# A change to a kernel

A Trainium2 kernel in Tile for eight cores. Each change is traced through the code before it is run; then its result is given, and at the end why.

## The inputs

From the reference program:

~~~python
D_MODEL = 2048
BATCH = 1
SEQ = 1024
DEPTH = 1
GRID_W = 64
NA_HEADS = 8
NA_HEAD_DIM = 128
NA_WIDTH = NA_HEADS * NA_HEAD_DIM
NA_MAX_ROWS = 8
NA_COLS = 16
SG_GROUPS = 8
SG_GROUP_DIM = 128
SG_WIDTH = SG_GROUPS * SG_GROUP_DIM
SG_CHUNK = 128
SPLIT_WIDTHS = (NA_WIDTH, NA_WIDTH, NA_WIDTH, NA_WIDTH, SG_WIDTH, SG_WIDTH, SG_WIDTH, D_MODEL, D_MODEL)
N_IN = sum(SPLIT_WIDTHS)
SPLIT_POINTS = tuple(int(s) for s in np.cumsum(SPLIT_WIDTHS)[:-1])
RMS_EPS = 1e-6
LN_EPS = 1e-5
kernel_name = "hybrid_natten_gmlp_encoder"
_first_inputs = setup_float32
_narrow_inputs = setup_float32
_drawn_inputs = setup_float32
def setup_float32(seed: int = 0) -> dict:
    key = jax.random.key(0)
    ks = jax.random.split(key, 14)
    f32 = jnp.float32
    n = lambda k, shape: jax.random.normal(k, shape, f32)
    return {
        "x": n(ks[0], (BATCH, SEQ, D_MODEL)),
        "pre_norm_g": 1.0 + 0.02 * n(ks[1], (DEPTH, D_MODEL)),
        "post_norm_g": 1.0 + 0.02 * n(ks[2], (DEPTH, D_MODEL)),
        "w_in": n(ks[3], (DEPTH, D_MODEL, N_IN)) * D_MODEL ** -0.5,
        "na_rpb": 0.1 * n(ks[4], (DEPTH, NA_HEADS, 2 * NA_MAX_ROWS - 1, 2 * NA_COLS - 1)),
        "sg_ln_g": 1.0 + 0.02 * n(ks[5], (DEPTH, SG_WIDTH)),
        "sg_ln_b": 0.02 * n(ks[6], (DEPTH, SG_WIDTH)),
        "sg_w": n(ks[7], (DEPTH, SG_GROUPS, SG_CHUNK, SG_CHUNK)) * SG_CHUNK ** -0.5,
        "sg_b": 1.0 + 0.02 * n(ks[8], (DEPTH, SG_GROUPS, SG_CHUNK)),
        "w_proj_a": n(ks[9], (DEPTH, NA_WIDTH, D_MODEL)) * NA_WIDTH ** -0.5,
        "w_proj_b": n(ks[10], (DEPTH, SG_WIDTH, D_MODEL)) * SG_WIDTH ** -0.5,
        "w_out": n(ks[11], (DEPTH, D_MODEL, D_MODEL)) * D_MODEL ** -0.5,
    }
def setup_float32(seed=0):
    import zlib
    import numpy as np
    out = dict(_first_inputs(seed))
    spreads = {}
    factors = {'post_norm_g': 31.014,
     'na_rpb': 107.651,
     'sg_ln_g': 95.514,
     'sg_ln_b': 92.795,
     'sg_b': 109.005,
     'w_proj_a': 3.451}
    for name, (base, spread) in spreads.items():
        noise = np.random.default_rng([zlib.crc32(name.encode()), seed]).standard_normal(out[name].shape)
        drawn = base * np.exp(spread * noise) if base else spread * noise
        out[name] = __import__('jax').numpy.asarray(drawn.astype(out[name].dtype))
    for name, factor in factors.items():
        out[name] = (out[name] * factor).astype(out[name].dtype)
    return out
def setup_float32(seed=0):
    out = dict(_narrow_inputs(seed))
    wider = {'post_norm_g': 3.11, 'sg_ln_g': 4.63, 'sg_ln_b': 4.63, 'sg_b': 4.63}
    for name, times in wider.items():
        mean = out[name].mean()
        out[name] = (mean + times * (out[name] - mean)).astype(out[name].dtype)
    return out
def setup_float32(seed=0):
    import zlib
    import numpy as np
    out = dict(_drawn_inputs(seed))
    spreads = {}
    factors = {}
    for name, (base, spread) in spreads.items():
        noise = np.random.default_rng([zlib.crc32(name.encode()), seed]).standard_normal(out[name].shape)
        drawn = base * np.exp(spread * noise) if base else spread * noise
        out[name] = __import__('jax').numpy.asarray(drawn.astype(out[name].dtype))
    for name, factor in factors.items():
        out[name] = (out[name] * factor).astype(out[name].dtype)
    return out
def setup_inputs():
    return {k: jnp.asarray(v).astype(jnp.bfloat16) for k, v in setup_float32(0).items()}
~~~

## The kernel

This version passes the check below. Lines that stand in the diff are not repeated here, as marked.

~~~python
from concourse import bass, mybir
F32 = mybir.dt.float32
BF = mybir.dt.bfloat16
ALU = mybir.AluOpType
ACT = mybir.ActivationFunctionType
AX = mybir.AxisListType
GROUPS = [list(range(8))]
NEG = -1.0e30
ALL8 = ("core_a", "core_b", "hbm")
def input_shard_spec():
    return {
        "post_norm_g": (None, ALL8),
        "na_rpb": (None, ALL8, None, None),
        "sg_ln_g": (None, ALL8),
        "sg_ln_b": (None, ALL8),
        "sg_w": (None, ALL8, None, None),
        "sg_b": (None, ALL8, None),
        "w_proj_a": (None, None, ALL8),
        "w_proj_b": (None, None, ALL8),
        "w_out": (None, None, ALL8),
    }
def kernel(tc, ins, outs):
    nc = tc.nc
    V, S, P, T, D = nc.vector, nc.scalar, nc.gpsimd, nc.tensor, nc.sync
    out = outs[0][0]
    x = ins["x"][0]
    w_in = ins["w_in"][0]
    pid = D.partition_id()
    from contextlib import ExitStack
    with ExitStack() as es:
        cst = es.enter_context(tc.sbuf_pool(name="cst", bufs=1))
# ... lines 32 to 154 stand in the diff
            vsf = act.tile([128, 8, 128], F32, name="vsf", tag="vsf")
            stl = act.tile([128, 8, 6], F32, name="stl")
            with tc.psum_pool(name="ps1", bufs=1, reuse_waits="tile") as ps1:
# ... lines 158 to 186 stand in the diff
                rows = w_in[512 * p:512 * p + 512, :]
                for i, s in enumerate((3, 6, 4)):
                    D.dma_start(
                        out=w[:, :, i, :],
                        in_=rows[:, bass.ds(pid * 128 + 1024 * s, 128)].rearrange("(k p) n -> p k n", p=128),
                    )
                wz.append(w)
            wpa = wts.tile([128, 8, 256], BF, name="wpa")
            D.dma_start(out=wpa[:], in_=ins["w_proj_a"][0].rearrange("(k p) n -> p k n", p=128))
            wpb = wts.tile([128, 8, 256], BF, name="wpb")
            D.dma_start(out=wpb[:], in_=ins["w_proj_b"][0].rearrange("(k p) n -> p k n", p=128))
            ps2 = es.enter_context(tc.psum_pool(name="ps2", bufs=1, reuse_waits="tile"))
            def acc_tile():
# ... lines 200 to 226 stand in the diff
                         start=True, stop=True)
                if nb == 5:
                    T.matmul(sp[:, 512:640], lhsT=qT[:, 128 * j:128 * j + 128],
                             rhs=kT[:, 128 * k0 + 512:128 * k0 + 640], start=True, stop=True)
                sb = act.tile([128, 640], F32, name="sb", tag="sb", bufs=2)
                mx = act.tile([128, 4], F32, name="mx", tag="mx", bufs=2)
                V.tensor_tensor_reduce(out=sb[:, 0:n], in0=sp[:, 0:n], in1=tab.rearrange("p a b -> p (a b)"),
                                       scale=1.0, scalar=-3.0e38, op0=ALU.add, op1=ALU.max,
                                       accum_out=mx[:, 0:1])
                V.tensor_scalar(mx[:, 1:2], mx[:, 0:1], -1.0, None, ALU.mult)
                pr = act.tile([128, 640], BF, name="pr", tag="pr", bufs=2)
                S.activation(pr[:, 0:n], sb[:, 0:n], ACT.Exp, bias=mx[:, 1:2], accum_out=mx[:, 2:3])
                V.reciprocal(mx[:, 3:4], mx[:, 2:3])
                pn = act.tile([128, 640], BF, name="pn", tag="pn", bufs=2)
                V.tensor_scalar(pn[:, 0:n], pr[:, 0:n], mx[:, 3:4], None, ALU.mult)
                pt = ps2.tile([128, 640], BF, name="pt")
                for b in range(nb):
                    T.transpose(pt[:, 128 * b:128 * b + 128], pn[:, 128 * b:128 * b + 128], ident[:])
                ptb = act.tile([128, 640], BF, name="ptb", tag="ptb", bufs=2)
                S.copy(ptb[:, 0:n], pt[:, 0:n])
                return k0, nb, ptb
            zas = [proj_in(wz, 0, 1, h) for h in range(2)]
            for h in range(2):
                silu2(z2a, zas[h], h)
            for h in range(2):
                op = ps2.tile([128, 512], F32, name="op")
                for jj in range(4):
                    k0, nb, ptb = attention(4 * h + jj)
# ... lines 255 to 261 stand in the diff
            for t in range(8):
                tmp = act.tile([128, 8, 6], F32, name="tmp", tag="tmp", bufs=2)
# ... lines 264 to 278 stand in the diff
                V.scalar_tensor_tensor(uz[:, c], us[h][:], 0.5, z2b[:, c], ALU.mult, ALU.mult)
            for h in range(2):
                c = slice(512 * h, 512 * h + 512)
                gps = ps2.tile([128, 4, 128], F32, name="op", tag="op")
                for t in range(4):
                    T.matmul(gps[:, t, :], lhsT=vn[:, 4 * h + t, :], rhs=wT[:], start=True, stop=True)
# ... lines 285 to 291 stand in the diff
            for p in range(4):
                w = wts.tile([128, 4, 512], BF, name=f"wg_{p}", tag=f"w1_{p}")
                rows = w_in[512 * p:512 * p + 512, :]
                for i in range(2):
                    D.dma_start(
                        out=w[:, :, 256 * i:256 * i + 256],
                        in_=rows[:, bass.ds(pid * 256 + 7168 + 2048 * i, 256)].rearrange("(k p) n -> p k n", p=128),
                    )
                wg.append(w)
            sig = {}
            for h in range(2):
                sg4 = act.tile([128, 4, 512], BF, name=f"sig{h}", tag="z2a" if h == 0 else "vsf")
# ... lines 304 to 310 stand in the diff
            for p in range(4):
                w = wts.tile([128, 4, 256], BF, name=f"wo_{p}", tag=f"wz_{p}")
                D.dma_start(out=w[:], in_=ins["w_out"][0][512 * p:512 * p + 512, :].rearrange("(k p) n -> p k n", p=128))
                wo.append(w)
        mg = [[shr.tile([128, 8, 512], BF, name=f"mg{h}{b}", tag=f"hm{2 * h + b}") for b in range(2)] for h in range(2)]
        og = [shr.tile([128, 8, 129], F32, name=f"og{n}") for n in range(8)]
        shared2 = [mg[h][b][:] for h in range(2) for b in range(2)] + [t[:] for t in og]
        with tc.collective(replica_groups=GROUPS, shared_outs=shared2, sems=12) as cc:
            sem = list(cc.sems)
# ... lines 320 to 362 stand in the diff
~~~

## The check

Each version is built for the chip and then run in the instruction-level simulator with its race detector on. The run must end, and the outputs must be finite and agree with the reference within bounds. A version can fail by a data race, a semaphore race, a deadlock, NaN or inf, wrong values, a read of memory that it has not written, or a refusal by the build. The simulator fills memory that was never written with NaN and refuses most reads of bytes that still belong to an earlier tile. Tile gives a tile its slot at its first write; tiles of one tag take their slots in the order in which the code first writes them, while other ready work may be reordered; a deadlock over slots is found when the kernel is built. The race detector takes semaphore waits and drains, with what follows from them, as order. Queue order serves between TensorE's matmuls and transposes, except in the row-tile case below; on another engine it does not order a compute instruction's write after an earlier compute instruction's read, whatever the distance. It also counts as data races, when nothing orders them, two engines on one PSUM bank and 32-partition quadrant, reads included; two matmuls from different row tiles of one tiling mode into one bank and quadrant; and two Pool instructions in which different Q7 cores both read or both write the same 16 partitions, the cores being counted from each operand's start partition. A wait on an engine's compute instruction covers its earlier compute instructions. Most reads of SBUF or PSUM bytes last written under another tensor's name are refused, padding included.

## Change 1, to the kernel above

~~~diff
--- before.py
+++ after.py
@@ -32,123 +32,137 @@
         wts = es.enter_context(tc.sbuf_pool(name="wts", bufs=1))
         act = es.enter_context(tc.sbuf_pool(name="act", bufs=1))
         shr = es.enter_context(tc.sbuf_pool(name="shr", bufs=1))
-        xo = act.tile([128, 2048], BF, name="xo", tag="xr", bufs=2)
-        D.dma_start(out=xo[:, 0:1024], in_=x[bass.ds(pid * 128, 128), 0:1024])
-        D.dma_start(out=xo[:, 1024:2048], in_=x[bass.ds(pid * 128, 128), 1024:2048])
-        st = cst.tile([128, 128], BF, name="st")
-        V.memset(st[:], 0.0)
-        S.dma_start(out=st[0:16, :], in_=ins["pre_norm_g"][0].rearrange("(a b) -> a b", b=128))
-        P.dma_start(out=st[16:17, :], in_=ins["sg_ln_g"][:, :])
-        P.dma_start(out=st[32:47, 0:31], in_=ins["na_rpb"][0, 0])
-        P.dma_start(out=st[32:47, 32:63], in_=ins["na_rpb"][0, 0])
-        w1 = []
-        for p in range(4):
-            w = wts.tile([128, 4, 4, 128], BF, name=f"w1_{p}", tag=f"w1_{p}")
-            rows = w_in[512 * p:512 * p + 512, :]
-            for s in range(3):
-                D.dma_start(
-                    out=w[:, :, s, :],
-                    in_=rows[:, bass.ds(pid * 128 + 1024 * s, 128)].rearrange("(k p) n -> p k n", p=128),
-                )
-            D.dma_start(
-                out=w[:, :, 3, :],
-                in_=rows[:, bass.ds(pid * 128 + 5120, 128)].rearrange("(k p) n -> p k n", p=128),
-            )
-            w1.append(w)
-        ident = cst.tile([128, 128], BF, name="ident")
-        P.memset(ident[:], 0.0)
-        P.affine_select(out=ident[:], in_=ident[:], pattern=[[-1, 128]], compare_op=ALU.not_equal,
-                        fill=1.0, base=0, channel_multiplier=1)
-        oh = cst.tile([128, 192], BF, name="oh")
-        P.memset(oh[:], 0.0)
-        P.affine_select(out=oh[0:32, :], in_=oh[0:32, :], pattern=[[1, 192]],
-                        compare_op=ALU.not_equal, fill=1.0, base=-78, channel_multiplier=1)
-        P.affine_select(out=oh[32:64, :], in_=oh[32:64, :], pattern=[[1, 192]],
-                        compare_op=ALU.not_equal, fill=1.0, base=-142, channel_multiplier=1)
-        msk = cst.tile([128, 64], F32, name="msk")
-        P.memset(msk[:], 0.0)
-        for h in range(2):
-            r = slice(64 * h, 64 * h + 64)
-            P.affine_select(out=msk[r, 0:48], in_=msk[r, 0:48], pattern=[[1, 48]], compare_op=ALU.is_ge,
-                            fill=NEG, base=8, channel_multiplier=-1)
-            P.affine_select(out=msk[r, 16:64], in_=msk[r, 16:64], pattern=[[-1, 48]], compare_op=ALU.is_ge,
-                            fill=NEG, base=7 - 16, channel_multiplier=1)
-        mhalf = cst.tile([128, 8], F32, name="mhalf")
-        P.memset(mhalf[:], -0.5)
-        ones = cst.tile([1, 128], BF, name="ones")
-        P.memset(ones[:], 1.0)
-        wsg = cst.tile([128, 128], BF, name="wsg")
-        P.dma_start(out=wsg[:], in_=ins["sg_w"][0, 0])
-        bb = cst.tile([128, 128], BF, name="bb")
-        P.dma_start(out=bb[:], in_=ins["sg_ln_b"][0].partition_broadcast(128))
-        bsg = cst.tile([1, 128], BF, name="bsg")
-        P.dma_start(out=bsg[:], in_=ins["sg_b"][0])
-        pg = cst.tile([128, 256], BF, name="pg")
-        P.dma_start(out=pg[:], in_=ins["post_norm_g"][0].partition_broadcast(128))
-        hT = [shr.tile([128, 8, 512], BF, name=f"hT{p}", tag=f"hm{p}") for p in range(4)]
+        hT = [shr.tile([128, 4096], BF, name=f"hT{p}", tag=f"hm{p}") for p in range(4)]
+        rsr = shr.tile([128, 8, 129], F32, name="rsr")
         sta = shr.tile([128, 8, 8, 6], F32, name="sta")
         ya = [shr.tile([128, 8, 512], BF, name=f"ya{h}") for h in range(2)]
         yb = [shr.tile([128, 8, 512], BF, name=f"yb{h}") for h in range(2)]
-        gT = cst.tile([128, 17], F32, name="gT")
-        rpT = cst.tile([128, 16], BF, name="rpT")
-        V.memset(rpT[:], 0.0)
-        G = cst.tile([128, 16, 64], F32, name="G")
-        Gi = cst.tile([128, 10, 64], F32, name="Gi")
-        wT = cst.tile([128, 128], BF, name="wT")
-        Tc = cst.tile([128, 128], F32, name="Tc")
-        shared1 = [t[:] for t in hT] + [sta[:]] + [t[:] for t in ya + yb]
-        with tc.collective(replica_groups=GROUPS, shared_outs=shared1, sems=9) as cc:
+        def hblk(k, t0, n):
+            if k < 4:
+                v = hT[0][:, 2048 * (k // 2):2048 * (k // 2) + 2048].rearrange("p (r f) -> p r f", r=8)
+                return v[:, t0:t0 + n, 128 * (k % 2):128 * (k % 2) + 128]
+            v = hT[k // 4][:].rearrange("p (r f) -> p r f", r=8)
+            return v[:, t0:t0 + n, 128 * (k % 4):128 * (k % 4) + 128]
+        shared1 = [t[:] for t in hT] + [rsr[:], sta[:]] + [t[:] for t in ya + yb]
+        scr = nc.dram_tensor("rpb_rows", [66, 465], BF)
+        with tc.collective(replica_groups=GROUPS, shared_outs=shared1, sems=11) as cc:
             sem = list(cc.sems)
             def gather(dst, src, i, pat):
                 inc = cc.remote_dma_broadcast_einops(dst, src, remote_sem=sem[i], repeat=pat)
                 cc.wait_inc(sem[i], inc, acquire=[dst])
-            with tc.psum_pool(name="ps0", bufs=1) as ps0:
-                stp = ps0.tile([128, 128], BF, name="stp")
-                T.transpose(stp[:], st[:], ident[:])
-                S.copy(gT[:], stp[:, 0:17])
-                V.tensor_copy(rpT[0:32, 0:15], stp[0:32, 32:47])
-                V.tensor_copy(rpT[32:64, 1:16], stp[32:64, 32:47])
+            PIECES = [(0, 2), (2, 2), (4, 4), (8, 4), (12, 4)]
+            with tc.psum_pool(name="ps0", bufs=1) as ps0, tc.manual_schedule():
+                st = cst.tile([16, 128], BF, name="st")
+                S.dma_start(out=st[:], in_=ins["pre_norm_g"][0].rearrange("(a b) -> a b", b=128))
+                xo = act.tile([128, 2048], BF, name="xo", tag="xr", bufs=2)
+                for a, b in ((0, 512), (512, 1024), (1024, 2048)):
+                    D.dma_start(out=xo[:, a:b], in_=x[bass.ds(pid * 128, 128), a:b])
+                w1 = [wts.tile([128, 4, 4, 128], BF, name=f"w1_{p}", tag=f"w1_{p}") for p in range(4)]
+                def load_w1(k0, n):
+                    rows = w_in[128 * k0:128 * (k0 + n), :]
+                    for i, sp_ in enumerate((0, 1, 2, 5)):
+                        D.dma_start(
+                            out=w1[k0 // 4][:, k0 % 4:k0 % 4 + n, i, :],
+                            in_=rows[:, bass.ds(pid * 128 + 1024 * sp_, 128)].rearrange("(k p) n -> p k n", p=128),
+                        )
+                load_w1(0, 2)
+                ident = cst.tile([128, 128], BF, name="ident")
+                P.memset(ident[:], 0.0)
+                P.affine_select(out=ident[:], in_=ident[:], pattern=[[-1, 128]], compare_op=ALU.not_equal,
+                                fill=1.0, base=0, channel_multiplier=1)
+                zero = cst.tile([128, 512], BF, name="zero", tag="zero")
+                V.memset(zero[:], 0.0)
+                ones = cst.tile([128, 128], BF, name="ones")
+                V.memset(ones[:], 1.0)
+                eps = cst.tile([128, 1], F32, name="eps")
+                V.memset(eps[:], 1e-6)
+                mhalf = cst.tile([128, 8], F32, name="mhalf")
+                V.memset(mhalf[:], -0.5)
+                gT = cst.tile([128, 17], F32, name="gT")
+                wT = cst.tile([128, 128], BF, name="wT")
+                Tc = cst.tile([128, 128], F32, name="Tc")
+                warm = ps0.tile([128, 512], F32, name="warm")
+                def spin(n):
+                    for _ in range(n):
+                        T.matmul(warm[:], lhsT=zero[:, 0:128], rhs=zero[:], start=True, stop=True)
+                spin(3)
+                stp = ps0.tile([128, 16], BF, name="stp")
+                T.transpose(stp[:], st[:], ident[0:16, 0:16])
+                V.tensor_copy(gT[:, 0:16], stp[:])
+                for i, (k0, n) in enumerate(PIECES):
+                    tp = ps0.tile([128, 4, 128], BF, name="tp", bufs=2)
+                    for b in range(n):
+                        T.transpose(tp[:, b, :], xo[:, 128 * (k0 + b):128 * (k0 + b) + 128], ident[:])
+                    h_ = act.tile([128, n, 128], BF, name=f"hs{i}", tag=f"hs{i}")
+                    V.tensor_tensor(h_[:], tp[:, 0:n, :], gT[:, k0:k0 + n].unsqueeze(2).to_broadcast([128, n, 128]),
+                                    ALU.mult)
+                    dst = hT[0][:, 2048 * i:2048 * i + 2048] if i < 2 else hT[i - 1][:]
+                    gather(dst.rearrange("p (r f) -> p r f", r=8), h_[:].rearrange("p a b -> p (a b)"), i,
+                           "R p f -> S p R f")
+                    if i < 4:
+                        nk, nn = PIECES[i + 1]
+                        P.memset(w1[nk // 4][0:1, nk % 4:nk % 4 + 1, :, 0:1], 0.0)
+                        load_w1(nk, nn)
                 sq = act.tile([128, 2048], BF, name="sq", tag="ot", bufs=2)
-                ss = act.tile([128, 2], F32, name="ss")
-                S.activation(sq[:, 0:1024], xo[:, 0:1024], ACT.Square, accum_out=ss[:, 0:1])
-                S.activation(sq[:, 1024:2048], xo[:, 1024:2048], ACT.Square, accum_out=ss[:, 1:2])
-                ms = act.tile([128, 1], F32, name="ms")
-                V.tensor_tensor(ms[:], ss[:, 0:1], ss[:, 1:2], ALU.add)
-                V.tensor_scalar(ms[:], ms[:], 1.0 / 2048, 1e-6, ALU.mult, ALU.add)
-                rs = act.tile([128, 1], F32, name="rs")
-                P.tensor_tensor(rs[:], ms[:], mhalf[:, 0:1], ALU.pow)
-                xn = act.tile([128, 2048], BF, name="xn", tag="xr", bufs=2)
-                hs = []
-                for p in range(4):
-                    c = slice(512 * p, 512 * p + 512)
-                    V.tensor_scalar(xn[:, c], xo[:, c], rs[:], None, ALU.mult)
-                    tp = ps0.tile([128, 4, 128], BF, name="tp", bufs=2)
-                    for b in range(4):
-                        T.transpose(tp[:, b, :], xn[:, 512 * p + 128 * b:512 * p + 128 * b + 128], ident[:])
-                    h_ = act.tile([128, 4, 128], BF, name=f"hs{p}", tag=f"hs{p}")
-                    for b in range(4):
-                        if b % 2 == 0:
-                            V.tensor_scalar(h_[:, b, :], tp[:, b, :], gT[:, 4 * p + b:4 * p + b + 1], None, ALU.mult)
-                        else:
-                            S.mul(h_[:, b, :], tp[:, b, :], gT[:, 4 * p + b:4 * p + b + 1])
-                    hs.append(h_)
-                    gather(hT[p][:], h_[:].rearrange("p a b -> p (a b)"), p, "R p f -> S p R f")
-                gp = ps0.tile([128, 64, 16], F32, name="gp")
-                for kc in range(64):
-                    T.matmul(gp[:, kc, :], lhsT=oh[:, 63 - kc:191 - kc], rhs=rpT[:], start=True, stop=True)
-                V.tensor_tensor(G[:], gp[:].rearrange("p k e -> p e k"),
-                                msk[:].unsqueeze(1).to_broadcast([128, 16, 64]), ALU.add)
-                V.tensor_copy(Gi[:], G[:, 3:13, :])
-                V.memset(Gi[0:64, 8:10, :], NEG)
-                V.memset(Gi[64:128, 0:1, :], NEG)
-                V.memset(Gi[64:128, 9:10, :], NEG)
+                ss = act.tile([128, 3], F32, name="ss")
+                for i, (a, b) in enumerate(((0, 512), (512, 1024), (1024, 2048))):
+                    S.activation(sq[:, a:b], xo[:, a:b], ACT.Square, accum_out=ss[:, i:i + 1])
+                wsg = cst.tile([128, 128], BF, name="wsg")
+                S.dma_start(out=wsg[:], in_=ins["sg_w"][0, 0])
+                bb = cst.tile([128, 128], BF, name="bb")
+                S.dma_start(out=bb[:], in_=ins["sg_ln_b"][0].partition_broadcast(128))
+                bsg = cst.tile([1, 128], BF, name="bsg")
+                S.dma_start(out=bsg[:], in_=ins["sg_b"][0])
+                ms = act.tile([128, 2], F32, name="ms")
+                V.tensor_reduce(ms[:, 0:1], ss[:], AX.X, ALU.add)
+                V.tensor_scalar(ms[:, 1:2], ms[:, 0:1], 1.0 / 2048, 1e-6, ALU.mult, ALU.add)
+                rmsg = act.tile([128, 129], F32, name="rmsg")
+                P.tensor_tensor(rmsg[:, 128:129], ms[:, 1:2], mhalf[:, 0:1], ALU.pow)
+                rhi = act.tile([128, 1], BF, name="rhi")
+                V.tensor_copy(rhi[:], rmsg[:, 128:129])
+                rlo = act.tile([128, 2], F32, name="rlo")
+                V.tensor_copy(rlo[:, 0:1], rhi[:])
+                V.tensor_tensor(rlo[:, 1:2], rmsg[:, 128:129], rlo[:, 0:1], ALU.subtract)
+                dg = act.tile([128, 2, 128], BF, name="dg")
+                for i in range(2):
+                    V.tensor_scalar(dg[:, i, :], ident[:], rlo[:, i:i + 1], None, ALU.mult)
+                spin(4)
+                rsp = ps0.tile([128, 128], F32, name="rsp")
+                for i in range(2):
+                    T.matmul(rsp[:], lhsT=ones[:], rhs=dg[:, i, :], start=(i == 0), stop=(i == 1))
+                V.tensor_copy(rmsg[:, 0:128], rsp[:])
+                gather(rsr[:], rmsg[:], 9, "R p f -> S p R f")
                 wtp = ps0.tile([128, 128], BF, name="wtp")
                 T.transpose(wtp[:], wsg[:], ident[:])
                 V.tensor_copy(wT[:], wtp[:])
                 tps = ps0.tile([128, 128], F32, name="tps")
                 T.matmul(tps[:], lhsT=bb[:], rhs=wT[:], start=True, stop=False)
-                T.matmul(tps[:], lhsT=ones[:], rhs=bsg[:], start=False, stop=True)
+                T.matmul(tps[:], lhsT=ones[0:1, :], rhs=bsg[:], start=False, stop=True)
                 V.tensor_copy(Tc[:], tps[:])
+            G = cst.tile([128, 14, 64], BF, name="G")
+            Gi = cst.tile([128, 10, 64], BF, name="Gi")
+            msk = cst.tile([128, 64], BF, name="msk")
+            P.memset(msk[:], 0.0)
+            for h in range(2):
+                r = slice(64 * h, 64 * h + 64)
+                P.affine_select(out=msk[r, 0:48], in_=msk[r, 0:48], pattern=[[1, 48]], compare_op=ALU.is_ge,
+                                fill=NEG, base=8, channel_multiplier=-1)
+                P.affine_select(out=msk[r, 16:64], in_=msk[r, 16:64], pattern=[[-1, 48]], compare_op=ALU.is_ge,
+                                fill=NEG, base=7 - 16, channel_multiplier=1)
+            S.dma_start(out=scr[:, :], in_=ins["na_rpb"][0, 0].flatten().partition_broadcast(66))
+            for h in range(2):
+                S.dma_start(out=G[64 * h:64 * h + 64],
+                            in_=bass.AP(scr[:, :].tensor, 465 + (1 - h) * 31 + 15, [[464, 64], [31, 14], [1, 64]]))
+            V.tensor_tensor(G[:], G[:], msk[:].unsqueeze(1).to_broadcast([128, 14, 64]), ALU.add)
+            V.tensor_copy(Gi[:], G[:, 2:12, :])
+            V.memset(Gi[0:64, 8:10, :], NEG)
+            V.memset(Gi[64:128, 0:1, :], NEG)
+            V.memset(Gi[64:128, 9:10, :], NEG)
+            pg = cst.tile([128, 256], BF, name="pg")
+            S.dma_start(out=pg[:], in_=ins["post_norm_g"][0].partition_broadcast(128))
+            lg = cst.tile([128, 1], BF, name="lg")
+            S.dma_start(out=lg[:], in_=ins["sg_ln_g"][0].rearrange("(p o) -> p o", o=1))
+            V.tensor_copy(gT[:, 16:17], lg[:])
             qT = act.tile([128, 1024], BF, name="qT")
             kT = act.tile([128, 1024], BF, name="kT")
             vv = act.tile([128, 8, 128], BF, name="vv")
@@ -158,29 +172,33 @@
                 pv = [ps1.tile([128, 2, 256], F32, name=f"pv{i}") for i in range(4)]
                 pq = [ps1.tile([128, 512], F32, name=f"pq{h}") for h in range(2)]
                 pk = [ps1.tile([128, 512], F32, name=f"pk{h}") for h in range(2)]
-                for p in range(4):
+                for k0, n in PIECES:
                     for t in range(8):
-                        for b in range(4):
-                            T.matmul(pv[t // 2][:, t % 2, :], lhsT=hT[p][:, t, 128 * b:128 * b + 128],
-                                     rhs=w1[p][:, b, 2:4, :],
-                                     start=(p == 0 and b == 0 and t % 2 == 0), stop=(p == 3 and b == 3),
+                        for k in range(k0, k0 + n):
+                            T.matmul(pv[t // 2][:, t % 2, :], lhsT=hblk(k, t, 1)[:, 0, :],
+                                     rhs=w1[k // 4][:, k % 4, 2:4, :],
+                                     start=(k == 0 and t % 2 == 0), stop=(k == 15),
                                      skip_group_check=True)
                     for s, dst in ((0, pq), (1, pk)):
                         for h in range(2):
-                            for b in range(4):
-                                T.matmul(dst[h][:].rearrange("p (a n) -> p a n", a=4), lhsT=w1[p][:, b, s, :],
-                                         rhs=hT[p][:, 4 * h:4 * h + 4, 128 * b:128 * b + 128],
-                                         start=(p == 0 and b == 0), stop=(p == 3 and b == 3))
+                            for k in range(k0, k0 + n):
+                                T.matmul(dst[h][:].rearrange("p (a n) -> p a n", a=4), lhsT=w1[k // 4][:, k % 4, s, :],
+                                         rhs=hblk(k, 4 * h, 4), start=(k == 0), stop=(k == 15))
                 for i in range(4):
-                    S.copy(vv[:, 2 * i:2 * i + 2, :], pv[i][:, :, 0:128])
                     for j in range(2):
-                        V.bn_stats(stl[:, 2 * i + j, :], pv[i][:, j, 128:256])
+                        t = 2 * i + j
+                        S.mul(vv[:, t, :], pv[i][:, j, 0:128], rsr[:, t, 128:129])
+                        V.bn_stats(stl[:, t, :], pv[i][:, j, 128:256])
                     S.copy(vsf[:, 2 * i:2 * i + 2, :], pv[i][:, :, 128:256])
-                gather(sta[:].rearrange("p a b c -> p a (b c)"), stl[:].rearrange("p b c -> p (b c)"), 4, "R p f -> S p R f")
+                gather(sta[:].rearrange("p a b c -> p a (b c)"), stl[:].rearrange("p b c -> p (b c)"), 4 + 6, "R p f -> S p R f")
                 for h in range(2):
                     c = slice(512 * h, 512 * h + 512)
-                    S.mul(qT[:, c], pq[h][:], 128 ** -0.5)
-                    V.tensor_copy(kT[:, c], pk[h][:])
+                    V.scalar_tensor_tensor(qT[:, c].rearrange("p (a n) -> p a n", a=4),
+                                           pq[h][:].rearrange("p (a n) -> p a n", a=4), 128 ** -0.5,
+                                           rsr[:, 4 * h:4 * h + 4, 0:128], ALU.mult, ALU.mult)
+                    V.tensor_tensor(kT[:, c].rearrange("p (a n) -> p a n", a=4),
+                                    pk[h][:].rearrange("p (a n) -> p a n", a=4),
+                                    rsr[:, 4 * h:4 * h + 4, 0:128], ALU.mult)
             wz = []
             for p in range(4):
                 w = wts.tile([128, 4, 3, 128], BF, name=f"wz_{p}", tag=f"wz_{p}")
@@ -200,27 +218,32 @@
                 return ps2.tile([128, 512], F32, name="acc", tag="acc", bufs=4)
             def proj_in(w, i, width, h):
                 ps = acc_tile()
-                for p in range(4):
-                    for b in range(4):
-                        lhsT = w[p][:, b, i, :] if width == 1 else w[p][:, b, 128 * i:128 * i + 128]
-                        T.matmul(ps[:].rearrange("p (a n) -> p a n", a=4), lhsT=lhsT,
-                                 rhs=hT[p][:, 4 * h:4 * h + 4, 128 * b:128 * b + 128],
-                                 start=(p == 0 and b == 0), stop=(p == 3 and b == 3))
+                for k in range(16):
+                    p, b = k // 4, k % 4
+                    lhsT = w[p][:, b, i, :] if width == 1 else w[p][:, b, 128 * i:128 * i + 128]
+                    T.matmul(ps[:].rearrange("p (a n) -> p a n", a=4), lhsT=lhsT, rhs=hblk(k, 4 * h, 4),
+                             start=(k == 0), stop=(k == 15))
                 return ps
             z2a = act.tile([128, 1024], F32, name="z2a", tag="z2a")
             z2b = act.tile([128, 1024], F32, name="z2b")
             uz = act.tile([128, 1024], F32, name="uz")
+            def rsv(h):
+                return rsr[:, 4 * h:4 * h + 4, 0:128]
+            def r4(ap):
+                return ap.rearrange("p (a n) -> p a n", a=4)
             def silu2(dst, ps, h):
+                c = slice(512 * h, 512 * h + 512)
+                V.tensor_tensor(r4(dst[:, c]), r4(ps[:]), rsv(h), ALU.mult)
                 th = act.tile([128, 512], F32, name="th", tag="th", bufs=2)
-                S.activation(th[:], ps[:], ACT.Tanh, scale=0.5)
-                V.scalar_tensor_tensor(dst[:, 512 * h:512 * h + 512], th[:], 1.0, ps[:], ALU.add, ALU.mult)
+                S.activation(th[:], dst[:, c], ACT.Tanh, scale=0.5)
+                V.scalar_tensor_tensor(dst[:, c], th[:], 1.0, dst[:, c], ALU.add, ALU.mult)
             def attention(j):
                 if j < 2:
-                    k0, nb, tab = 0, 4, G[:, (7 if j == 0 else 5):(15 if j == 0 else 13), :]
+                    k0, nb, tab = 0, 4, G[:, (6 if j == 0 else 4):(14 if j == 0 else 12), :]
                 elif j < 6:
                     k0, nb, tab = j - 2, 5, Gi[:]
                 else:
-                    k0, nb, tab = 4, 4, G[:, (3 if j == 6 else 1):(11 if j == 6 else 9), :]
+                    k0, nb, tab = 4, 4, G[:, (2 if j == 6 else 0):(10 if j == 6 else 8), :]
                 n = 128 * nb
                 sp = ps2.tile([128, 640], F32, name="sp")
                 T.matmul(sp[:, 0:512], lhsT=qT[:, 128 * j:128 * j + 128], rhs=kT[:, 128 * k0:128 * k0 + 512],
@@ -255,7 +278,7 @@
                     for b in range(nb):
                         T.matmul(op[:, 128 * jj:128 * jj + 128], lhsT=vv[:, k0 + b, :],
                                  rhs=ptb[:, 128 * b:128 * b + 128], start=(b == 0), stop=(b == nb - 1))
-                yo = act.tile([128, 512], BF, name=f"yao{h}", tag=f"hs{h}")
+                yo = act.tile([128, 512], BF, name=f"yao{h}", tag=f"hs{1 + h}")
                 V.scalar_tensor_tensor(yo[:], op[:], 0.5, z2a[:, 512 * h:512 * h + 512], ALU.mult, ALU.mult)
                 gather(ya[h][:], yo[:], 5 + h, "R p f -> S p R f")
             mv = act.tile([128, 8, 2], F32, name="mv")
@@ -264,15 +287,20 @@
                 V.tensor_copy(tmp[:], sta[:, :, t, :])
                 V.bn_aggr(mv[:, t, :], tmp[:].rearrange("p a b -> p (a b)"))
             ve = act.tile([128, 8], F32, name="ve")
-            V.tensor_scalar(ve[:], mv[:, :, 1], 1e-5, None, ALU.add)
+            rcol = rsr[:, :, 128]
+            V.tensor_tensor(ve[:], mv[:, :, 1], rcol, ALU.mult)
+            V.tensor_tensor(ve[:], ve[:], rcol, ALU.mult)
+            V.tensor_scalar(ve[:], ve[:], 1e-5, None, ALU.add)
             rl = act.tile([128, 8], F32, name="rl")
             P.tensor_tensor(rl[:], ve[:], mhalf[:], ALU.pow)
+            V.tensor_tensor(rl[:], rl[:], rcol, ALU.mult)
             vn = act.tile([128, 8, 128], BF, name="vn")
             for t in range(8):
                 V.tensor_scalar(vn[:, t, :], vsf[:, t, :], mv[:, t, 0:1], rl[:, t:t + 1], ALU.subtract, ALU.mult)
             zbs = [proj_in(wz, 1, 1, h) for h in range(2)]
             for h in range(2):
                 silu2(z2b, zbs[h], h)
+                P.tensor_tensor(r4(z2b[:, 512 * h:512 * h + 512]), r4(z2b[:, 512 * h:512 * h + 512]), rsv(h), ALU.mult)
             us = [proj_in(wz, 2, 1, h) for h in range(2)]
             for h in range(2):
                 c = slice(512 * h, 512 * h + 512)
@@ -285,7 +313,7 @@
                 sgv = act.tile([128, 4, 128], F32, name="sgv", tag="th", bufs=2)
                 V.scalar_tensor_tensor(sgv[:], gps[:], gT[:, 16:17],
                                        Tc[:].unsqueeze(1).to_broadcast([128, 4, 128]), ALU.mult, ALU.add)
-                yo = act.tile([128, 512], BF, name=f"ybo{h}", tag=f"hs{2 + h}")
+                yo = act.tile([128, 512], BF, name=f"ybo{h}", tag=f"hs{3 + h}")
                 V.tensor_tensor(yo[:], sgv[:].rearrange("p a b -> p (a b)"), uz[:, c], ALU.mult)
                 gather(yb[h][:], yo[:], 7 + h, "R p f -> S p R f")
             wg = []
@@ -304,7 +332,8 @@
                 for i in range(4):
                     ps = proj_in(wg, i, 2, h)
                     th = act.tile([128, 512], F32, name="th", tag="th", bufs=2)
-                    S.activation(th[:], ps[:], ACT.Tanh, scale=0.5)
+                    V.tensor_tensor(r4(th[:]), r4(ps[:]), rsv(h), ALU.mult)
+                    S.activation(th[:], th[:], ACT.Tanh, scale=0.5)
                     V.tensor_scalar(sg4[:, i, :], th[:], 1.0, 0.5, ALU.add, ALU.mult)
                     sig[i, h] = sg4[:, i, :]
             wo = []
@@ -320,43 +349,66 @@
             def gather2(dst, src, i, pat):
                 inc = cc.remote_dma_broadcast_einops(dst, src, remote_sem=sem[i], repeat=pat)
                 cc.wait_inc(sem[i], inc, acquire=[dst])
-            for h in range(2):
-                for b in range(2):
-                    pa = acc_tile()
-                    for r in range(8):
-                        T.matmul(pa[:], lhsT=wpa[:, r, 128 * b:128 * b + 128], rhs=ya[h][:, r, :],
-                                 start=(r == 0), stop=(r == 7))
-                    pb = acc_tile()
-                    for r in range(8):
-                        T.matmul(pb[:], lhsT=wpb[:, r, 128 * b:128 * b + 128], rhs=yb[h][:, r, :],
-                                 start=(r == 0), stop=(r == 7))
-                    m1 = act.tile([128, 512], F32, name="m1", tag="th", bufs=2)
-                    V.tensor_tensor(m1[:], pa[:], sig[b, h], ALU.mult)
-                    m2 = act.tile([128, 512], F32, name="m2", tag="sb", bufs=2)
-                    V.tensor_tensor(m2[:], pb[:], sig[2 + b, h], ALU.mult)
-                    mo = act.tile([128, 512], BF, name=f"mo{h}{b}", tag=f"hs{2 * h + b}")
-                    V.tensor_tensor(mo[:], m1[:], m2[:], ALU.add)
-                    gather2(mg[h][b][:], mo[:], 2 * h + b, "R p f -> S p R f")
+            xt = []
             for n in range(8):
-                h, i = n // 4, n % 4
-                po = ps2.tile([128, 256], F32, name="acc", tag="acc", bufs=4)
-                for b in range(2):
-                    for r in range(8):
-                        kb = 2 * r + b
-                        T.matmul(po[:], lhsT=mg[h][b][:, r, 128 * i:128 * i + 128], rhs=wo[kb // 4][:, kb % 4, :],
-                                 start=(b == 0 and r == 0), stop=(b == 1 and r == 7))
-                os_ = act.tile([128, 129], F32, name=f"os{n}", tag="os", bufs=3)
+                if n < 2:
+                    t = act.tile([128, 2048], BF, name=f"x{n}", tag="xr", bufs=2)
+                elif n < 4:
+                    t = act.tile([128, 2048], BF, name=f"x{n}", tag="z2b" if n == 2 else "uz")
+                else:
+                    t = wts.tile([128, 2048], BF, name=f"x{n}", tag=f"w1_{n - 4}")
+                D.dma_start(out=t[:], in_=x[128 * n:128 * n + 128, :])
+                xt.append(t)
+            def evict(n, po):
+                os_ = act.tile([128, 129], F32, name=f"os{n}", tag="os", bufs=4)
                 junk = act.tile([128, 256], BF, name="junk", tag="pr", bufs=2)
                 S.activation(junk[:], po[:], ACT.Square, accum_out=os_[:, 128:129])
                 V.tensor_tensor(os_[:, 0:128].bitcast(BF), po[:], pg[:], ALU.mult)
                 gather2(og[n][:], os_[:], 4 + n, "R p f -> S p R f")
-                xr = act.tile([128, 2048], BF, name="xr", tag="xr", bufs=2)
-                D.dma_start(out=xr[:], in_=x[128 * n:128 * n + 128, :])
+            def final(n):
                 sm = act.tile([128, 3], F32, name="sm", tag="sm", bufs=2)
                 V.tensor_reduce(sm[:, 0:1], og[n][:, :, 128], AX.X, ALU.add)
-                V.tensor_scalar(sm[:, 1:2], sm[:, 0:1], 1.0 / 2048, 1e-6, ALU.mult, ALU.add)
-                P.tensor_tensor(sm[:, 2:3], sm[:, 1:2], mhalf[:, 0:1], ALU.pow)
+                S.activation(sm[:, 1:2], sm[:, 0:1], ACT.Sqrt, scale=1.0 / 2048, bias=eps[:])
+                V.reciprocal(sm[:, 2:3], sm[:, 1:2])
                 ot = act.tile([128, 8, 256], BF, name="ot", tag="ot", bufs=2)
-                V.scalar_tensor_tensor(ot[:], og[n][:, :, 0:128].bitcast(BF), sm[:, 2:3],
-                                       xr[:].rearrange("p (r e) -> p r e", r=8), ALU.mult, ALU.add)
-                D.dma_start(out=out[128 * n:128 * n + 128, :], in_=ot[:].rearrange("p r e -> p (r e)"))
+                o = og[n][:, :, 0:128].bitcast(BF)
+                xv = xt[n][:].rearrange("p (r e) -> p r e", r=8)
+                S.mul(ot[:, 0:4, :], o[:, 0:4, :], sm[:, 2:3])
+                V.tensor_scalar(ot[:, 4:8, :], o[:, 4:8, :], sm[:, 2:3], None, ALU.mult)
+                for g in (4, 0):
+                    V.tensor_tensor(ot[:, g:g + 4, :], ot[:, g:g + 4, :], xv[:, g:g + 4, :], ALU.add)
+                    D.dma_start(out=out[128 * n:128 * n + 128, 256 * g:256 * g + 1024],
+                                in_=ot[:, g:g + 4, :].rearrange("p r e -> p (r e)"))
+            with tc.manual_schedule():
+                for h in range(2):
+                    for b in range(2):
+                        pa = acc_tile()
+                        for r in range(8):
+                            T.matmul(pa[:], lhsT=wpa[:, r, 128 * b:128 * b + 128], rhs=ya[h][:, r, :],
+                                     start=(r == 0), stop=(r == 7))
+                        m1 = act.tile([128, 512], F32, name="m1", tag="th", bufs=2)
+                        V.tensor_tensor(m1[:], pa[:], sig[b, h], ALU.mult)
+                        pb = acc_tile()
+                        for r in range(8):
+                            T.matmul(pb[:], lhsT=wpb[:, r, 128 * b:128 * b + 128], rhs=yb[h][:, r, :],
+                                     start=(r == 0), stop=(r == 7))
+                        m2 = act.tile([128, 512], F32, name="m2", tag="sb", bufs=2)
+                        V.tensor_tensor(m2[:], pb[:], sig[2 + b, h], ALU.mult)
+                        mo = act.tile([128, 512], BF, name=f"mo{h}{b}", tag=f"hs{1 + 2 * h + b}")
+                        V.tensor_tensor(mo[:], m1[:], m2[:], ALU.add)
+                        gather2(mg[h][b][:], mo[:], 2 * h + b, "R p f -> S p R f")
+                junk0 = act.tile([128, 1], F32, name="junk0")
+                S.activation(junk0[:], eps[:], ACT.Sqrt)
+                for n in range(8):
+                    h, i = n // 4, n % 4
+                    po = ps2.tile([128, 256], F32, name="acc", tag="acc", bufs=4)
+                    for b in range(2):
+                        for r in range(8):
+                            kb = 2 * r + b
+                            T.matmul(po[:], lhsT=mg[h][b][:, r, 128 * i:128 * i + 128], rhs=wo[kb // 4][:, kb % 4, :],
+                                     start=(b == 0 and r == 0), stop=(b == 1 and r == 7))
+                    evict(n, po)
+                    if n >= 3:
+                        final(n - 3)
+                for n in range(5, 8):
+                    final(n)
~~~

### Trace

1. Hunks in order.
 - Setup: `hT` becomes flat [128, 4096]. `rsr` [128, 8, 129] F32 joins `shr`, DRAM `scr` is new, and sems go 9 → 11. The RMS scale leaves `h_` and is gathered separately (sem 9). `oh`, `rpT` and `gp` go. `zero`, `eps`, `dg`, `rmsg`, `rhi`, `rlo` and `lg` come. `G`, `Gi` and `msk` become BF.
 - Projection: loops over `PIECES`; q, k and v are scaled by `rsr`; `sta` moves to sem 10.
 - `proj_in`, `silu2` and `attention`: `hblk` indexing, scaling, and table indices down by one.
 - Tags: `yao`/`ybo` on hs1–hs4. LN is scaled by `rcol`, `z2b` by Pool, and `th` is scaled before Tanh.
 - Tail: x prefetched into the xr, z2b, uz and w1 tags; `os` bufs 3 → 4; Sqrt plus reciprocal; two halves of `ot`; a manual schedule.

2. Does `hblk` address what the gathers wrote? Pieces 0 and 1 go to `hT[0][:, 2048 * i:...]` with r=8, f=256. For k=3, `hblk` takes the half at 2048, columns 128:256, which is piece 1's second block. For k=4 it takes `hT[1]`, f=512, columns 0:128; piece 2 writes `hT[i - 1]` = hT[1]. For k=15 it takes hT[3], columns 384:512. All agree. Sems: 0–4 pieces, 5–6 ya, 7–8 yb, 9 rsr, 10 sta. That is eleven distinct sems for `sems=11`; the second collective uses 0–11 of 12.

3. Is the deferred scale algebraically right? `dg` holds ident times the high and low parts of r. `ones`ᵀ·`dg` then puts r[n] in every partition, and column 128 holds r[p]. After the gather, `rsr[:, t, 0:128]` scales token columns and `rsr[:, t, 128:129]` scales token partitions. q, k, v, `z2a`, `z2b` and the gates each receive one factor. u's factor arrives through the Pool product on `z2b`. For LN, var·r·r + 1e-5, power −0.5, times r equals scaling before the norm. The values close.

4. Does the bias table still match? The source offset is 465 + (1−h)·31 + 15 + 464p + 31e + kc. That is scr row 1+p, column 31(e+1−h) + (kc−p+15). The old G[e] was rpb[e] for h=0 and rpb[e−1] for h=1, so new index e equals old e+1. The slices 7:15 → 6:14, 1:9 → 0:8 and 3:13 → 2:12 follow. The largest index, with p=63, e=13, kc=63, h=0, is 465+46+29232+403+63 = 30209, under 66·465 = 30690. Entries outside the 16-column window are finite neighbours and get −1e30. All 66 rows are written by the broadcast DMA.

5. Is the `scr` read ordered after its write? Both DMAs leave the scalar queue. The Trainium skill's DMA page says one queue does not order a read after an earlier write; a completion wait is needed. No explicit wait is printed, so the order rests on Tile recording `scr` by its tensor, which the raw `bass.AP(scr[:, :].tensor, ...)` does name. The printed lines do not settle it, so it remains a risk.

6. New PSUM and operands. `ps0` holds warm, stp, tp×2, rsp, wtp and tps: 7 banks of 8. Every Pool operand is in SBUF. `T.transpose(stp[:], st[:], ident[0:16, 0:16])` gives [128, 16], and 16 is even. `lhsT=ones[0:1, :]` matches `bsg` with one partition. `P.memset(w1...)` precedes each load of the same bytes, so the load overwrites the zeros.

7. Manual order in the tail: can `os` or `acc` block? `evict(n)` runs before `final(n-3)`. `os` needs a free slot of four at n=4, released when gather 0 has read it, and nothing later on that engine is required for that. `ot` cycles two slots through its output DMAs. x1 takes the second turn of tag xr after `xo`, whose readers are finished. No cycle appears.

8. Space: the tags are packed hard, so the bytes per partition are added. All four SBUF pools stay open together in `es`.
 - wts: w1 4·4096, wz 4·3072, wpa and wpb 8192 → 36864.
 - shr: hm 32768, ya/yb 32768, sta 1536, og 8·4128 = 33024, rsr 4128 → 104224.
 - act: xr 8192, ot 8192, hs 512 + 4·1024 = 4608, qT/kT/vv 6144, vsf 4096, stl 192, z2a/z2b/uz 12288, th 4096, sb 5120, pr/pn/ptb 7680, mx 32, tmp 384, mv/ve/rl 128, vn 2048, os 4·516 = 2064, ss/ms/rmsg/rhi/rlo/dg 1058, sm and junk0 28 → 66350.
 - cst: st, ident and ones 768, zero 1024, eps/mhalf/gT 104, wT 256, Tc 512, wsg/bb/bsg 768, G 1792, Gi 1280, msk 128, pg 512, lg 2 → 7146.
 - Total: 214584.

9. Against which limit? The Trainium skill's SBUF page gives 224 KiB less a 16 KiB descriptor scratch, about 208 KiB = 212992 bytes. The sum is 1592 over, before padding of small tiles. Does the same sum reject the passing version? There wts is 36864, shr 100096, act 64276 (os 3·516, hs 4096, no rmsg or dg) and cst 10244 (G 4096, Gi 2560, oh 384, msk 256). That totals 211480, under by 1512. The limit is therefore consistent with the passing code, and the growth of 3104 crosses it. The BF tables save about 3.1 KB in cst, while `rsr` alone adds 4128.

10. Could any slot be shared to recover 1592 bytes? `rmsg`, `dg` and `zero` have tags of their own, and no printed line gives them another's tag. `hs0` no longer serves any later tile. Nothing printed brings the total back.

11. Weighing: values, indices, sems and banks close. Two places stay open: the `scr` order, possible only if the raw DRAM tensor is untracked, and the space total, which is over on every schedule and met at the build. The space total ranks first. The doubt is whether the scratch is reserved in full, as the page says "about". The forecast is a refusal for lack of SBUF space. If the build does allow it, the riskiest access is the `scr` read.

Verdict before the run: the build refuses it (chance of passing: 42 in 100).

### Result

The version was refused by the build.

~~~text
ValueError: Not enough space for pool "shr" with 101.78125 kb per partition, max_allocated=0 in MemoryType.SB. There was 99.65625 kb per partition left
Pool allocated at kernel.py:41
~~~

## Trying a fix

Steps 8 and 9 found it: `shr` needs 104224 bytes, printed as 101.78125 kb, with 99.65625 left, so 2176 bytes are missing rather than 1592. Short-lived `zero`, `dg`, `rmsg` and `hs0` hold private slots; sharing later tiles' tags frees about 2564 bytes and keeps `rsr`.

~~~diff
--- before.py
+++ after.py
@@ -71,5 +71,5 @@
                 P.affine_select(out=ident[:], in_=ident[:], pattern=[[-1, 128]], compare_op=ALU.not_equal,
                                 fill=1.0, base=0, channel_multiplier=1)
-                zero = cst.tile([128, 512], BF, name="zero", tag="zero")
+                zero = act.tile([128, 512], BF, name="zero", tag="uz")
                 V.memset(zero[:], 0.0)
                 ones = cst.tile([128, 128], BF, name="ones")
@@ -94,5 +94,5 @@
                     for b in range(n):
                         T.transpose(tp[:, b, :], xo[:, 128 * (k0 + b):128 * (k0 + b) + 128], ident[:])
-                    h_ = act.tile([128, n, 128], BF, name=f"hs{i}", tag=f"hs{i}")
+                    h_ = act.tile([128, n, 128], BF, name=f"hs{i}", tag=f"hs{i}" if i else "z2b")
                     V.tensor_tensor(h_[:], tp[:, 0:n, :], gT[:, k0:k0 + n].unsqueeze(2).to_broadcast([128, n, 128]),
                                     ALU.mult)
@@ -117,5 +117,5 @@
                 V.tensor_reduce(ms[:, 0:1], ss[:], AX.X, ALU.add)
                 V.tensor_scalar(ms[:, 1:2], ms[:, 0:1], 1.0 / 2048, 1e-6, ALU.mult, ALU.add)
-                rmsg = act.tile([128, 129], F32, name="rmsg")
+                rmsg = act.tile([128, 129], F32, name="rmsg", tag="os", bufs=4)
                 P.tensor_tensor(rmsg[:, 128:129], ms[:, 1:2], mhalf[:, 0:1], ALU.pow)
                 rhi = act.tile([128, 1], BF, name="rhi")
@@ -124,5 +124,5 @@
                 V.tensor_copy(rlo[:, 0:1], rhi[:])
                 V.tensor_tensor(rlo[:, 1:2], rmsg[:, 128:129], rlo[:, 0:1], ALU.subtract)
-                dg = act.tile([128, 2, 128], BF, name="dg")
+                dg = act.tile([128, 2, 128], BF, name="dg", tag="vn")
                 for i in range(2):
                     V.tensor_scalar(dg[:, i, :], ident[:], rlo[:, i:i + 1], None, ALU.mult)
~~~

The four tiles gave 1024, 512, 516 and 512 bytes, so 2564 come free against 2176 missing. Each is last read before its tag's next tile is first written, and none is larger than that tag's slot, so no slot cycle arises. The margin is only 388 bytes. The larger risk is a fault that the refusal hid, first of all the order of the `scr` read after its write. Chance of passing: 72 in 100.

The patched version passed the check.

The run confirms that the four shared tags bring the pools within one partition and that nothing else in this check fails; the patched version was not run on a chip. It cures the fault. It gives up private slots: `z2b`, `uz` and `vn` now wait for `hs0`, `zero` and `dg`, and an `os` tile for `rmsg`. No hunk was tested alone, and the margin of 388 bytes is an unpadded sum.

## Why change 1 failed

The rule is that all pools open together must fit one partition, padding included. The Trainium skill's SBUF page gives the limit, about 208 KiB on trn2. The passing kernel was protected only by its margin: 1512 bytes before padding, against a net growth of 3104.

On a chip. The build refuses this version, so no program exists and nothing reaches a chip.

The trace in hindsight. The forecast was right, and step 8 decided it with its total of the four pools. If the build's limit is exactly 212992 bytes, which the message does not print, its total came out 584 bytes below what the build counted. Rounding each printed tile up to 32 bytes accounts for 424 of them; the printed tiles do not explain the rest. One false statement: step 9's "The BF tables save about 3.1 KB in cst". The tables save 2304 + 1280 + 128 = 3712; 3098 is the net change of `cst`. Step 10 holds for the tags as the change wrote them, but the patched version shows that later tiles' tags could take four of the early ones. The result removes step 11's doubt about the scratch reserve. Step 5's `scr` order could not be judged from a refusal; the patched version keeps those lines and passed.

To carry over. When a change to a kernel with nearly full SBUF adds a gathered buffer and several single-use tiles, add up all open pools in bytes per partition, old and new, against about 208 KiB, and allow for padding.
